# A change to a kernel

A Trainium2 kernel in raw Bass. Each change is traced through the code before it is run; then its result is given, and at the end why.

## The inputs

From the reference program:

~~~python
D_MODEL = 1024
BATCH = 1
SEQ = 1024
DEPTH = 1
DEC_BATCH = 1
DEC_SEQ = 64
PAST_LEN = 256
CHUNK = 64
HEAD_DIM = 64
N_FOX_HEADS = 8
N_SWA_HEADS = 8
N_SWA_KV = 2
SWA_GROUP = N_SWA_HEADS // N_SWA_KV
WINDOW = 128
WIN_CHUNKS = WINDOW // CHUNK
Q_BLOCK = 128
FOX_W = N_FOX_HEADS * HEAD_DIM
SWA_QW = N_SWA_HEADS * HEAD_DIM
SWA_KVW = N_SWA_KV * HEAD_DIM
MIX_W = FOX_W + SWA_QW
PROJ_W = 3 * FOX_W + N_FOX_HEADS + SWA_QW + 2 * SWA_KVW
N_GROUPS = 4
EXPERTS_PER_GROUP = 8
N_EXPERTS = N_GROUPS * EXPERTS_PER_GROUP
TOP_K = 2
D_EXPERT = 128
FORGET_BIAS = 4.0
EPS = 1e-6
SCALE = HEAD_DIM ** -0.5
F32 = jnp.float32
kernel_name = 'hybrid_fox_swa_hmoe_stream_step'
_drawn_inputs = setup_inputs
def setup_inputs(seed: int = 0) -> dict:
    key = jax.random.key(seed)
    ks = jax.random.split(key, 24)
    nrm = jax.random.normal
    L = DEPTH
    return {
        'x_prompt': nrm(ks[0], (BATCH, SEQ, D_MODEL), F32),
        'x_sample': nrm(ks[1], (DEC_BATCH, DEC_SEQ, D_MODEL), F32),
        'cache_fox_k': nrm(ks[2], (L, DEC_BATCH, PAST_LEN, N_FOX_HEADS, HEAD_DIM), F32),
        'cache_fox_v': nrm(ks[3], (L, DEC_BATCH, PAST_LEN, N_FOX_HEADS, HEAD_DIM), F32),
        'cache_fox_logf': jax.nn.log_sigmoid(FORGET_BIAS + nrm(ks[4], (L, DEC_BATCH, PAST_LEN, N_FOX_HEADS), F32)),
        'cache_swa_k': nrm(ks[5], (L, DEC_BATCH, WINDOW, N_SWA_KV, HEAD_DIM), F32),
        'cache_swa_v': nrm(ks[6], (L, DEC_BATCH, WINDOW, N_SWA_KV, HEAD_DIM), F32),
        'g_mix_norm': 1.0 + 0.02 * nrm(ks[7], (L, D_MODEL), F32),
        'w_in': nrm(ks[8], (L, D_MODEL, PROJ_W), F32) * D_MODEL ** -0.5,
        'b_forget': FORGET_BIAS + 0.1 * nrm(ks[9], (L, N_FOX_HEADS), F32),
        'swa_sinks': 0.5 * nrm(ks[10], (L, N_SWA_HEADS), F32),
        'g_fox_out': 1.0 + 0.02 * nrm(ks[11], (L, FOX_W), F32),
        'g_swa_out': 1.0 + 0.02 * nrm(ks[12], (L, SWA_QW), F32),
        'w_out': nrm(ks[13], (L, MIX_W, D_MODEL), F32) * MIX_W ** -0.5,
        'g_ffn_norm': 1.0 + 0.02 * nrm(ks[14], (L, D_MODEL), F32),
        'w_router_group': nrm(ks[15], (L, D_MODEL, N_GROUPS), F32) * D_MODEL ** -0.5,
        'b_router_group': 0.01 * nrm(ks[16], (L, N_GROUPS), F32),
        'w_router_expert': nrm(ks[17], (L, D_MODEL, N_EXPERTS), F32) * D_MODEL ** -0.5,
        'b_router_expert': 0.01 * nrm(ks[18], (L, N_EXPERTS), F32),
        'w_gate': nrm(ks[19], (L, N_EXPERTS, D_MODEL, D_EXPERT), F32) * D_MODEL ** -0.5,
        'w_up': nrm(ks[20], (L, N_EXPERTS, D_MODEL, D_EXPERT), F32) * D_MODEL ** -0.5,
        'w_down': nrm(ks[21], (L, N_EXPERTS, D_EXPERT, D_MODEL), F32) * D_EXPERT ** -0.5,
        'g_final': 1.0 + 0.02 * nrm(ks[22], (D_MODEL,), F32),
    }
def setup_inputs(seed=0):
    import zlib
    import numpy as np
    out = dict(_drawn_inputs(seed))
    spreads = {}
    factors = {'g_fox_out': 2.974,
     'b_router_group': 24.112,
     'b_router_expert': 5.239,
     'g_final': 7.943,
     'g_swa_out': 6.109,
     'g_ffn_norm': 4.204}
    for name, (base, spread) in spreads.items():
        noise = np.random.default_rng([zlib.crc32(name.encode()), seed]).standard_normal(out[name].shape)
        drawn = base * np.exp(spread * noise) if base else spread * noise
        out[name] = jnp.asarray(drawn.astype(out[name].dtype))
    for name, factor in factors.items():
        out[name] = (out[name] * factor).astype(out[name].dtype)
    return out
~~~

## The kernel

This version passes the check below. Parts that the changes do not touch are left out, as marked.

~~~python
from contextlib import ExitStack
import concourse.bass as bass
import numpy as np
from concourse import mybir
F32 = mybir.dt.float32
F32R = mybir.dt.float32r
BF16 = mybir.dt.bfloat16
I32 = mybir.dt.int32
ALU = mybir.AluOpType
ACT = mybir.ActivationFunctionType
AX = mybir.AxisListType
P = 128
# ... lines 13 to 20 left out
NH = 8
# ... lines 22 to 32 left out
BIG = 1.0e30
# ... lines 34 to 39 left out
def build(nc, t):
    ctx = ExitStack()
    with ctx:
        def sb(name, shape, dt=F32):
            return ctx.enter_context(nc.sbuf_tensor(name, shape, dt))
        def sem(name):
            return ctx.enter_context(nc.semaphore(name))
# ... lines 47 to 74 left out
        sqT = [cut(big, at + u * NT * P, NT * P) for u in range(2)]
        at += 2 * NT * P
        sprob = [cut(big, at + u * 4 * P, 2, 2 * P) for u in range(2)]
# ... lines 78 to 166 left out
        identb, causal, before, onesb = (cb[:, n * P:(n + 1) * P] for n in range(4))
# ... lines 168 to 185 left out
        nm = sb("nm", [P, 16])
        rs = sb("rs", [P, 16])
# ... lines 188 to 190 left out
        over = sb("over", [1, NOVER + 1], I32)
        ps = [ctx.enter_context(nc.psum_tensor(f"ps{b}", [P, 1024], F32)) for b in range(4)]
        bank = [ps[b // 2][:, 512 * (b % 2):512 * (b % 2) + 512] for b in range(8)]
        h_dram = nc.dram_tensor("h_rows", (TOK, D), F32, kind="Internal").ap()
        y_dram = nc.dram_tensor("y_rows", (2 * TOK, D), F32, kind="Internal").ap()
        id_dram = nc.dram_tensor("id_rows", (P * NTILES, 2), I32, kind="Internal").ap()
        names = """const_in gain_in small_in wf_in cache_in kv_out w_out_in g_late_in eps_set
            square_done rms_done rstd_done xn_done xT_done xh_done xl_done wg_hi_set wg_lo_set proj_done evac_v evac_s
            lf_v lf_s c_mm c_ready wo_hi_set wo_lo_set
            pad_set aug_set kv_staged st_T st_copied_s st_copied_v qk_done nmax_done exp_done pT_a pT_b cp_a cp_b pv_done o_done recip
            s_aug s_staged s_kT s_kcp s_qT_T s_qT_cp s_qk s_nm s_nmc s_exp s_sexp s_pT s_cpv s_cps s_pv s_rc s_od
            o_stat o_rms o_rstd on_done oT_done oTh_done oTl_done om_done x2_done h_stat h_rms h_rstd h_done h_out_a h_out_b hT_done hT_copied r_done
            r_step r_exp r_mask r_mm r_id id_init id_out id_in
            pool_went idx_set dst_set g_done gT_done gT_cs gT_cv gu_done e_done ev_step hid_done hidT_done hidT_cp dn_done y_cs y_cv hg_set
            v_idx v_g v_w v_gT v_gTc v_gu v_e v_s v_hid v_hT v_hTc v_dn v_y v_out experts_done
            f_acc f_stat f_rms f_rstd f_fin f_out_a f_out_b""".split()
        s = {n: sem(n) for n in names}
        wg_in = [sem(f"wg_in{u}") for u in range(2)]
        x_in = [sem(f"x_in{u}") for u in range(2)]
        xr_in = [sem(f"xr_in{u}") for u in range(2)]
        w_in_slot = [sem(f"w_in_slot{k}") for k in range(NSLOT)]
        g_in = [sem(f"g_in{u}") for u in range(4)]
        y_out = [sem(f"y_out{u}") for u in range(2)]
        y_in = [sem(f"y_in{u}") for u in range(2)]
        x_rows = t["x_prompt"].rearrange("a s d -> (a s) d")
        xs_rows = t["x_sample"].rearrange("a s d -> (a s) d")
        w_in_dram = t["w_in"].rearrange("l (p c) n -> p (l c) n", c=C)
        def wg_cols(g):
            at_ = g * WG + (NH if g >= FOX_G else 0)
            return w_in_dram[:, :, at_:at_ + WG]
        def wg_dest(g, i):
            to, c0 = (fox_t, g * WG) if g < FOX_G else (swa_t, (g - FOX_G) * WG)
            return to[:, i, c0:c0 + WG]
        def row(ap, n):
            return ap.rearrange("(a n) -> a n", a=1).broadcast_to([P, n])
        EVAC_V, EVAC_S = 3 + (NG * NT + 1) // 2, 3 + NG * NT // 2
        STEPS = [(u, i) for u in range(2) for i in range(NT)]
        NS = len(STEPS)
        nblk = [i + 1 for i in range(NP_T)] + [1 + PAST // P]
        TWO = [i for i in range(NT) if nblk[i] > 4]
        SG = [("q", 0, 4), ("q", 4, 8), ("q", 8, 9), ("k", 0, 4), ("k", 4, 8), ("k", 8, 11)]
        SG_AT = {2: 0, 3: 1, 4: 2, 5: 3, 6: 4, 7: 5}
        SSG = [(0, 4), (4, 8), (8, 9)]
        SSG_AT = {3: 0, 5: 1, 7: 2}
        WO_AT = (4, 8, 12, 16)
        def keytile(i, b):
            return b if i < SAMPLE else [NT, NT + 1, SAMPLE][b]
        def skeytile(i, b):
            return i - 1 + b if i < SAMPLE else [NT, SAMPLE][b]
        block = ctx.enter_context(nc.Block())
        @block.sync
        def _(sp):
            sp.dma_start(x[0], x_rows[0:P, :]).then_inc(x_in[0], 16)
            sp.dma_start(g0[:, :], row(t["g_mix_norm"].rearrange("l d -> (l d)"), D)).then_inc(s["gain_in"], 16)
            sp.dma_start(cf[:, :], t["const_f"]).then_inc(s["const_in"], 16)
            sp.dma_start(wg_raw[0], wg_cols(0)).then_inc(wg_in[0], 16)
            sp.dma_start(wf_raw, w_in_dram[:, :, QKV:QKV + NH]).then_inc(s["wf_in"], 16)
            sp.dma_start(x[1], x_rows[P:2 * P, :]).then_inc(x_in[1], 16)
            small_loads = [
                (cb[:, :], t["const_b"]), (ci[:, :], t["const_i"]), (cr[:, :], t["const_r"]),
                (bf[:, :], row(t["b_forget"].rearrange("l d -> (l d)"), NH)),
                (sraw[:, :], row(t["swa_sinks"].rearrange("l d -> (l d)"), NH)),
                (br[:, 0:GRP], row(t["b_router_group"].rearrange("l d -> (l d)"), GRP)),
                (br[:, GRP:GRP + NE], row(t["b_router_expert"].rearrange("l d -> (l d)"), NE)),
                (wr_t[:, :, 0:GRP], t["w_router_group"].rearrange("l (p c) n -> p (l c) n", c=C)),
                (wr_t[:, :, GRP:GRP + NE], t["w_router_expert"].rearrange("l (p c) n -> p (l c) n", c=C)),
                (lf_t[:, NT:NK, :], t["cache_fox_logf"].rearrange("l b (t p) h -> p (l b t) h", p=P)),
                (g1[:, 0:512], row(t["g_fox_out"].rearrange("l d -> (l d)"), 512)),
                (g1[:, 512:D], row(t["g_swa_out"].rearrange("l d -> (l d)"), 512)),
            ]
            for dst, src in small_loads:
                sp.dma_start(dst, src).then_inc(s["small_in"], 16)
            with sp.Fori(1, NP_T // 2) as j:
                for u in range(2):
                    sp.wait_ge(s["xn_done"], j * 2 + (u - 1))
                    sp.dma_start(x[u], x_rows[ds(j * 2 * P + u * P, P), :]).then_inc(x_in[u], 16)
            sp.wait_ge(s["xn_done"], NT - 2)
            sp.dma_start(x[0][0:DEC, :], xs_rows).then_inc(x_in[0], 16)
            sp.wait_ge(s["xn_done"], NT)
            for g in range(1, NG):
                if g >= 2:
                    sp.wait_ge(s["proj_done"], NT * (g - 1))
                sp.dma_start(wg_raw[g % 2], wg_cols(g)).then_inc(wg_in[g % 2], 16)
            sp.wait_ge(s["evac_v"], EVAC_V)
            sp.wait_ge(s["evac_s"], EVAC_S)
            sp.dma_start(ck[:, :, 0:NH * DH], t["cache_fox_k"].rearrange("l b (t p) h d -> p (l b t) (h d)", p=P)).then_inc(s["cache_in"], 16)
            sp.dma_start(cv[:, :, :], t["cache_fox_v"].rearrange("l b (t p) h d -> p (l b t) (h d)", p=P)).then_inc(s["cache_in"], 16)
# ... lines 278 to 481 left out
        def _(act):
# ... lines 483 to 486 left out
            def norm(i, j, u):
# ... lines 488 to 492 left out
                act.activation(st[:, 2 + u:3 + u], st[:, u:u + 1], ACT.Sqrt, bias=eps[:, 0:1], scale=1.0 / D).then_inc(s["rms_done"], 1)
# ... lines 494 to 539 left out
            act.activation(lz[:, n:2 * n], lz[:, 2 * n:3 * n], ACT.Exp, scale=-1.0).then_inc(s["lf_s"], 1)
            act.wait_ge(s["lf_s"], 1)
            act.activation(lz[:, 2 * n:3 * n], lz[:, n:2 * n], ACT.Ln, bias=eps[:, 1:2]).then_inc(s["lf_s"], 1)
            def stage_q(h6, u, gi):
                _, a, b = SG[gi]
                act.wait_ge(s["st_T"], h6 + (gi + 1))
                act.activation(qT[u][0:DH + 1, a * P:b * P], bank[7][0:DH + 1, 0:(b - a) * P], ACT.Copy, scale=SCALE).then_inc(s["st_copied_s"], 1)
            act.wait_ge(s["aug_set"], 4)
            for gi in range(3):
                stage_q(0, 0, gi)
            def fexp(it, k):
                u, i = STEPS[k]
                n = nblk[i] * P
                act.wait_ge(s["nmax_done"], it * NS + (k + 1))
                if k >= 1:
                    act.wait_ge(s["pT_a"], it * NS + max(k - 1, 1))
                act.activation(prob[k % 2][:, 0:n], ps[k % 2][:, 0:n], ACT.Exp, bias=nm[:, k % 2:k % 2 + 1],
                               accum_out=rs[:, k % 4:k % 4 + 1]).then_inc(s["exp_done"], 1)
            def copy_b(it, k):
                u, i = STEPS[k]
                n = nblk[i] * P
                if n > 512:
                    seen = sum(nblk[STEPS[m][1]] > 4 for m in range(k + 1))
                    act.wait_ge(s["pT_b"], it * 2 * len(TWO) + seen)
                    act.wait_ge(s["pv_done"], it * NS + (k - 1))
                    act.activation(probT[k % 2][:, 512:n], bank[5][:, 0:n - 512], ACT.Copy).then_inc(s["cp_b"], 1)
            with act.Fori(0, NH // 2) as it:
                fexp(it, 0)
                for k in range(NS):
                    u, i = STEPS[k]
                    if k + 1 < NS:
                        fexp(it, k + 1)
                    if i in SG_AT and SG_AT[i] < 3:
                        stage_q(it * 12 + 6 * (u + 1), 1 - u, SG_AT[i])
                    copy_b(it, k)
            def stage_sq(g3, u, gi):
                a, b = SSG[gi]
                act.wait_ge(s["s_qT_T"], g3 + (gi + 1))
                act.activation(sqT[u][:, a * P:b * P], bank[7][:, 0:(b - a) * P], ACT.Copy, scale=SCALE).then_inc(s["s_qT_cp"], 1)
            for gi in range(3):
                stage_sq(0, 0, gi)
            def sexp(it, k):
                u, i = STEPS[k]
                lo = P if i == 0 else 0
# ... lines 584 to 594 stand in the diff
                    act.wait_ge(s["s_pT"], it * NS + (k + 1))
                    if k > 1:
                        act.wait_ge(s["s_pv"], it * NS + (k - 1))
                    act.activation(sprobT[1][:, 0:n], bank[5][:, 0:n], ACT.Copy).then_inc(s["s_cps"], 1)
            with act.Fori(0, 2) as it:
                sexp(it, 0)
                for k in range(NS):
                    u, i = STEPS[k]
                    if k + 1 < NS:
                        sexp(it, k + 1)
                    if i in SSG_AT:
                        stage_sq(it * 6 + 3 * (u + 1), 1 - u, SSG_AT[i])
                    scopy(it, k)
                    if k in WO_AT:
                        act.wait_ge(s["w_out_in"], 16)
                        c = it * (C // 2) + WO_AT.index(k)
                        act.activation(w_out_h[:, ds(c, 1), :].rearrange("p a n -> p (a n)"), fox[:, ds(c * D + w_out_at, D)],
                                       ACT.Copy).then_inc(s["wo_hi_set"], 1)
            act.wait_ge(s["s_od"], 2 * NS + 1)
            def norm_o(i, u):
                if not (isinstance(i, int) and i < 2):
                    act.wait_ge(s["oT_done"], i * 2 - 2)
                for v in range(2):
                    act.activation(on[u][:, 512 * v:512 * v + 512], o_all[:, ds(i, 1), 512 * v:512 * v + 512].rearrange("p a n -> p (a n)"),
                                   ACT.Square, accum_out=st[:, 2 * u + v:2 * u + v + 1]).then_inc(s["o_stat"], 1)
                act.wait_ge(s["o_stat"], i * 2 + 2)
                act.activation(st[:, 4 + 2 * u:6 + 2 * u], st[:, 2 * u:2 * u + 2], ACT.Sqrt, bias=eps[:, 0:1], scale=2.0 / D).then_inc(s["o_rms"], 1)
            def high_o(i, u):
                if not (isinstance(i, int) and i < 2):
                    act.wait_ge(s["om_done"], i - 1)
                for b in range(2):
                    act.wait_ge(s["oT_done"], i * 2 + (b + 1))
                    act.activation(oTh[u][:, 4 * b:4 * b + 4, :], bank[b].rearrange("p (c k) -> p c k", c=4), ACT.Copy).then_inc(s["oTh_done"], 1)
            def norm_h(i, u):
                act.wait_ge(s["x2_done"], i * 2 + 2)
                if not (isinstance(i, int) and i < 2):
                    act.wait_ge(s["hT_done"], i * 2 - 2)
                    act.wait_ge(s["h_out_b" if u else "h_out_a"], (i - u) * 8)
                act.activation(hh[u], o_all[:, ds(i, 1), :].rearrange("p a n -> p (a n)"), ACT.Square,
                               accum_out=st[:, 12:13]).then_inc(s["h_stat"], 1)
                act.wait_ge(s["h_stat"], i + 1)
                act.activation(st[:, 13:14], st[:, 12:13], ACT.Sqrt, bias=eps[:, 0:1], scale=1.0 / D).then_inc(s["h_rms"], 1)
# ... lines 637 to 660 left out
            act.activation(rt["eqg"], rt["lg"], ACT.Exp).then_inc(s["r_exp"], 1)
            act.wait_ge(s["r_exp"], 3)
            act.activation(small["e21"], small["m2"], ACT.Exp).then_inc(s["r_exp"], 1)
            def copy_gT(tt, u):
                act.wait_ge(s["gT_done"], tt * 2 + 1)
                if not (isinstance(tt, int) and tt < 2):
                    act.wait_ge(s["gu_done"], tt - 1)
                act.activation(hgT[u][:, 0:4, :], bank[0].rearrange("p (c k) -> p c k", c=4), ACT.Copy).then_inc(s["gT_cs"], 1)
            def gate_exp(tt, u):
# ... lines 670 to 672 left out
                act.activation(ex["e"][u], bank[2 + u][:, 0:FE], ACT.Exp, scale=-1.0).then_inc(s["e_done"], 1)
# ... lines 674 to 683 left out
            def estep(tt, u, last=2):
                if last >= 1:
                    gate_exp(tt + 1, 1 - u)
                copy_hid(tt, u)
                if last >= 2:
                    copy_gT(tt + 2, u)
                copy_y(tt, u)
            copy_gT(0, 0)
            copy_gT(1, 1)
# ... lines 693 to 701 left out
            with act.Fori(0, NOVER) as k:
                with act.If(k < n_over):
# ... lines 704 to 706 left out
                    act.activation(ex["e"][0], bank[2][:, 0:FE], ACT.Exp, scale=-1.0).then_inc(s["v_e"], 1)
# ... lines 708 to 712 left out
            def norm_f(i, u, rows):
# ... lines 714 to 719 left out
                act.activation(st[0:rows, 2 + u:3 + u], st[0:rows, u:u + 1], ACT.Sqrt, bias=eps[0:rows, 0:1], scale=1.0 / D).then_inc(s["f_rms"], 1)
# ... lines 721 to 727 left out
        def _(dve):
# ... lines 729 to 733 left out
            dve.sem_inc(s["s_od"], 1)
# ... lines 735 to 814 left out
                dve.wait_ge(s["st_T"], h6 + (gi + 1))
                dve.tensor_copy(kT[u][0:DH + 1, a * P:b * P], bank[7][0:DH + 1, 0:(b - a) * P]).then_inc(s["st_copied_v"], 1)
            for gi in range(3, 6):
                stage_k(0, 0, gi)
            def fmax(it, k):
                n = nblk[STEPS[k][1]] * P
                dve.wait_ge(s["qk_done"], it * NS + (k + 1))
                dve.tensor_reduce(nm[:, k % 2:k % 2 + 1], ps[k % 2][:, 0:n], AX.X, ALU.max, negate=True).then_inc(s["nmax_done"], 1)
            def copy_a(it, k):
                n = min(nblk[STEPS[k][1]] * P, 512)
                dve.wait_ge(s["pT_a"], it * NS + (k + 1))
                dve.tensor_copy(probT[k % 2][:, 0:n], bank[4][:, 0:n]).then_inc(s["cp_a"], 1)
            def fnorm(it, k):
                u, i = STEPS[k]
                dve.reciprocal(rc[:, k % 2:k % 2 + 1], rs[:, k % 4:k % 4 + 1]).then_inc(s["recip"], 1)
                dve.wait_ge(s["recip"], it * NS + (k + 1))
                dve.wait_ge(s["pv_done"], it * NS + (k + 1))
                dve.tensor_scalar(o_all[:, i, ds(it * 2 * DH + u * DH, DH)], bank[6][:, (k % 2) * DH:(k % 2) * DH + DH],
                                  rc[:, k % 2:k % 2 + 1], None, ALU.mult).then_inc(s["o_done"], 1)
            with dve.Fori(0, NH // 2) as it:
                fmax(it, 0)
                for k in range(NS):
                    u, i = STEPS[k]
                    if k + 1 < NS:
                        fmax(it, k + 1)
                    if i in SG_AT and SG_AT[i] >= 3:
                        stage_k(it * 12 + 6 * (u + 1), 1 - u, SG_AT[i])
                    copy_a(it, k)
                    if k >= 1:
                        fnorm(it, k - 1)
                fnorm(it, NS - 1)
            pairs = sraw[:, :].rearrange("p (v g) -> p g v", v=2)
            dve.tensor_copy(sink[:, :].rearrange("p (g v) -> p g v", v=2), pairs)
            dve.tensor_scalar(nsink[:, :].rearrange("p (g v) -> p g v", v=2), pairs, -1.0, None, ALU.mult).then_inc(s["s_aug"], 1)
            dve.wait_ge(s["s_aug"], 1)
            dve.memset(skT[0][DH:P, :], 0.0).then_inc(s["s_aug"], 1)
            dve.memset(skT[1][0:DH, :], 0.0).then_inc(s["s_aug"], 1)
            for gi, (a, b) in enumerate([(0, 4), (4, 8), (8, 10)]):
                dve.wait_ge(s["s_kT"], gi + 1)
                dve.tensor_copy(skT[0][0:DH, a * P:b * P], bank[4 + gi % 2][0:DH, 0:(b - a) * P])
                dve.tensor_copy(skT[1][DH:P, a * P:b * P], bank[4 + gi % 2][DH:P, 0:(b - a) * P]).then_inc(s["s_kcp"], 1)
# ... lines 856 to 867 stand in the diff
                dve.tensor_tensor(nm[:, a:a + 2], nm[:, 12:14], nsink[:, ds(g2, 2)], ALU.min).then_inc(s["s_nmc"], 1)
                dve.wait_ge(s["s_nmc"], n + 2)
                dve.tensor_tensor(nm[:, q:q + 2], nm[:, a:a + 2], sink[:, ds(g2, 2)], ALU.add).then_inc(s["s_nm"], 1)
            def scopy(it, k):
                if k % 2 == 0:
                    n = 2 * P if STEPS[k][1] == 0 else 4 * P
                    dve.wait_ge(s["s_pT"], it * NS + (k + 1))
                    dve.tensor_copy(sprobT[0][:, 0:n], bank[4][:, 0:n]).then_inc(s["s_cpv"], 1)
            def snorm(it, k):
                u, i = STEPS[k]
                a, q = 4 + 2 * (k % 3), 10 + 2 * (k % 3)
                n = it * NS * 2 + 2 * k
                dve.wait_ge(s["s_sexp"], it * NS + (k + 1))
                dve.tensor_tensor(rc[:, 2:4], rs[:, a:a + 2], rs[:, q:q + 2], ALU.add).then_inc(s["s_rc"], 1)
                dve.wait_ge(s["s_rc"], n + 1)
                dve.reciprocal(rc[:, 4:6], rc[:, 2:4]).then_inc(s["s_rc"], 1)
                dve.wait_ge(s["s_rc"], n + 2)
                dve.wait_ge(s["s_pv"], it * NS + (k + 1))
                o = o_all[:, i, :].rearrange("p (b g d) -> p b g d", g=4, d=DH)[:, 2:4, ds(it * 2 + u, 1), :]
                dve.tensor_tensor(o.rearrange("p b g d -> p b (g d)"),
                                  bank[6][:, (k % 2) * P:(k % 2) * P + P].rearrange("p (v d) -> p v d", v=2),
# ... lines 889 to 897 stand in the diff
                    if k in WO_AT:
                        c = it * (C // 2) + WO_AT.index(k)
                        dve.wait_ge(s["wo_hi_set"], c + 1)
                        dve.tensor_tensor(w_out_l[:, ds(c, 1), :].rearrange("p a n -> p (a n)"), fox[:, ds(c * D + w_out_at, D)],
                                          w_out_h[:, ds(c, 1), :].rearrange("p a n -> p (a n)").bitcast(F32),
                                          ALU.subtract).then_inc(s["wo_lo_set"], 1)
                snorm(it, NS - 1)
            dve.wait_ge(s["s_od"], 2 * NS + 1)
            def scale_o(i, u):
                dve.wait_ge(s["o_rms"], i + 1)
                dve.reciprocal(st[:, 8 + 2 * u:10 + 2 * u], st[:, 4 + 2 * u:6 + 2 * u]).then_inc(s["o_rstd"], 1)
                dve.wait_ge(s["o_rstd"], i + 1)
                for v in range(2):
                    cols = slice(512 * v, 512 * v + 512)
                    dve.scalar_tensor_tensor(out=on[u][:, cols], in0=o_all[:, ds(i, 1), cols].rearrange("p a n -> p (a n)"),
                                             scalar=st[:, 8 + 2 * u + v:9 + 2 * u + v], in1=g1[:, cols],
                                             op0=ALU.mult, op1=ALU.mult).then_inc(s["on_done"], 1)
            def add_x(i, j, u):
                dve.wait_ge(xr_in[u], j * 16 + 16)
                dve.wait_ge(s["om_done"], i + 1)
                dve.wait_ge(s["on_done"], i * 2 + 2)
                for v in range(2):
                    cols = slice(512 * v, 512 * v + 512)
                    dve.tensor_tensor(o_all[:, ds(i, 1), cols].rearrange("p a n -> p (a n)"), bank[2 + 2 * u + v], xr[u][:, cols],
                                      ALU.add).then_inc(s["x2_done"], 1)
            def scale_h(i, u):
                dve.wait_ge(s["h_rms"], i + 1)
                dve.reciprocal(st[:, 14:15], st[:, 13:14]).then_inc(s["h_rstd"], 1)
                dve.wait_ge(s["h_rstd"], i + 1)
                dve.scalar_tensor_tensor(out=hh[u], in0=o_all[:, ds(i, 1), :].rearrange("p a n -> p (a n)"),
                                         scalar=st[:, 14:15], in1=g0[:, :], op0=ALU.mult, op1=ALU.mult).then_inc(s["h_done"], 1)
            def low_o(i, u):
                if not (isinstance(i, int) and i < 2):
                    dve.wait_ge(s["om_done"], i - 1)
                for b in range(2):
                    dve.wait_ge(s["oTh_done"], i * 2 + (b + 1))
                    dve.tensor_tensor(oTl[u][:, 4 * b:4 * b + 4, :], bank[b].rearrange("p (c k) -> p c k", c=4),
                                      oTh[u][:, 4 * b:4 * b + 4, :].bitcast(F32), ALU.subtract).then_inc(s["oTl_done"], 1)
            for i in range(3):
                scale_o(i, i % 2)
# ... lines 938 to 1014 left out
            link(dve.tensor_copy(rt["q"].rearrange("p t e -> p (t e)"), qi))
            link(dve.tensor_scalar(rt["tmp"], rt["rank"], float(NTILES), None, ALU.mult))
            link(dve.scalar_tensor_tensor(out=rt["tmp"], in0=rt["q"], scalar=float(1 - P * NTILES), in1=rt["tmp"],
                                          op0=ALU.mult, op1=ALU.add))
            link(dve.tensor_tensor(rt["pos"], rt["tmp"], iota[:, None, :].to_broadcast([P, NT, NE]), ALU.add))
            link(dve.tensor_scalar(rt["q"], rt["q"], 1.0, None, ALU.min))
            link(dve.tensor_tensor(rt["tmp"], rt["q"], nov[:, 5, None, :].to_broadcast([P, NT, NE]), ALU.mult))
            link(dve.tensor_tensor(rt["pos"], rt["pos"], rt["tmp"], ALU.add))
            link(dve.tensor_scalar(small["m0"], valid, float(-SKIP), float(SKIP), ALU.mult, ALU.add))
            for c, oh in enumerate(("oh1", "oh2")):
                link(dve.tensor_tensor(rt[oh], rt[oh], rt["pos"], ALU.mult))
                link(dve.tensor_reduce(small["p1"], rt[oh], AX.X, ALU.add))
                link(dve.tensor_tensor(dest[:, :].rearrange("p (t c) -> p t c", c=2)[:, :, c], small["p1"], small["m0"], ALU.add))
            dve.sem_inc(s["r_mask"], 1)
            link(dve.tensor_tensor(ovc, incl[:, None, :].to_broadcast([P, NOVER, NE]),
                                   iota[:, 0:NOVER, None].to_broadcast([P, NOVER, NE]), ALU.is_le))
            link(dve.tensor_reduce(ovf, ovc, AX.X, ALU.add))
            link(dve.tensor_scalar(ovf, ovf, float(NE - 1), None, ALU.min))
            link(dve.tensor_copy(over[0:1, 1:NOVER + 1], ovf[0:1, :]))
            link(dve.tensor_copy(over[0:1, 0:1], incl[0:1, NE - 1:NE]))
            dve.sem_inc(s["r_mask"], 1)
            def copy_gT(tt, u):
                dve.wait_ge(s["gT_done"], tt * 2 + 2)
                if not (isinstance(tt, int) and tt < 2):
                    dve.wait_ge(s["gu_done"], tt - 1)
                dve.tensor_copy(hgT[u][:, 4:8, :], bank[1].rearrange("p (c k) -> p c k", c=4)).then_inc(s["gT_cv"], 1)
            def gate(tt, u):
                dve.wait_ge(s["e_done"], tt + 1)
                dve.tensor_scalar(ex["s"][u], ex["e"][u], 1.0, None, ALU.add).then_inc(s["ev_step"], 1)
                dve.wait_ge(s["ev_step"], tt * 3 + 1)
                dve.reciprocal(ex["r"][u], ex["s"][u]).then_inc(s["ev_step"], 1)
                dve.wait_ge(s["ev_step"], tt * 3 + 2)
                dve.tensor_tensor(ex["a"][u], ex["r"][u], bank[2 + u][:, 0:FE], ALU.mult).then_inc(s["ev_step"], 1)
                dve.wait_ge(s["ev_step"], tt * 3 + 3)
                dve.tensor_tensor(ex["hid"][u], ex["a"][u], bank[2 + u][:, FE:2 * FE], ALU.mult).then_inc(s["hid_done"], 1)
            def copy_y(tt, u):
                dve.wait_ge(s["dn_done"], tt + 1)
                if not (isinstance(tt, int) and tt < 2):
                    dve.wait_ge(y_out[u], (tt - u) * 8)
                dve.tensor_copy(yo[u][:, 512:D], bank[5]).then_inc(s["y_cv"], 1)
            copy_gT(0, 0)
            copy_gT(1, 1)
            gate(0, 0)
            def estep(tt, u, last=2):
                if last >= 1:
                    gate(tt + 1, 1 - u)
                if last >= 2:
                    copy_gT(tt + 2, u)
                copy_y(tt, u)
            estep(0, 0)
            estep(1, 1)
            with dve.Fori(1, NE // 2 - 1) as j:
                for u in range(2):
                    estep(j * 2 + u, u)
            estep(NE - 2, 0, 1)
            estep(NE - 1, 1, 0)
            n_over = dve.value_load(over[0:1, 0:1], min_val=0, max_val=NOVER)
            with dve.Fori(0, NOVER) as k:
                with dve.If(k < n_over):
                    dve.wait_ge(s["v_gT"], k * 2 + 2)
                    dve.tensor_copy(hgT[0][:, 4:8, :], bank[1].rearrange("p (c k) -> p c k", c=4)).then_inc(s["v_gTc"], 1)
                    dve.wait_ge(s["v_e"], k + 1)
                    dve.tensor_scalar(ex["s"][0], ex["e"][0], 1.0, None, ALU.add).then_inc(s["v_s"], 1)
                    dve.wait_ge(s["v_s"], k * 3 + 1)
                    dve.reciprocal(ex["r"][0], ex["s"][0]).then_inc(s["v_s"], 1)
                    dve.wait_ge(s["v_s"], k * 3 + 2)
                    dve.tensor_tensor(ex["a"][0], ex["r"][0], bank[2][:, 0:FE], ALU.mult).then_inc(s["v_s"], 1)
                    dve.wait_ge(s["v_s"], k * 3 + 3)
                    dve.tensor_tensor(ex["hid"][0], ex["a"][0], bank[2][:, FE:2 * FE], ALU.mult).then_inc(s["v_hid"], 1)
                    dve.wait_ge(s["v_dn"], k + 2)
                    dve.tensor_copy(yo[0][:, 512:D], bank[5]).then_inc(s["v_y"], 1)
            def add_y(i, j, u, rows):
                dve.wait_ge(y_in[u], j * 32 + 32)
                o = o_all[0:rows, ds(i, 1), :].rearrange("p a n -> p (a n)")
                dve.scalar_tensor_tensor(out=o, in0=ya[u][0:rows, :], scalar=wgt[0:rows, ds(i, 1)], in1=o,
                                         op0=ALU.mult, op1=ALU.add).then_inc(s["f_acc"], 1)
                dve.wait_ge(s["f_acc"], i * 2 + 1)
                dve.scalar_tensor_tensor(out=o, in0=yb[u][0:rows, :], scalar=wgt[0:rows, ds(i + NT, 1)], in1=o,
                                         op0=ALU.mult, op1=ALU.add).then_inc(s["f_acc"], 1)
            def scale_f(i, u, rows):
                dve.wait_ge(s["f_rms"], i + 1)
                dve.reciprocal(st[0:rows, 4 + u:5 + u], st[0:rows, 2 + u:3 + u]).then_inc(s["f_rstd"], 1)
                dve.wait_ge(s["f_rstd"], i + 1)
                dve.scalar_tensor_tensor(out=fin[u][0:rows, :], in0=o_all[0:rows, ds(i, 1), :].rearrange("p a n -> p (a n)"),
                                         scalar=st[0:rows, 4 + u:5 + u], in1=g1[0:rows, :],
                                         op0=ALU.mult, op1=ALU.mult).then_inc(s["f_fin"], 1)
            dve.wait_ge(s["g_late_in"], 32)
            add_y(0, 0, 0, P)
            with dve.Fori(0, NP_T // 2 - 1) as j:
                add_y(j * 2 + 1, j, 1, P)
                scale_f(j * 2, 0, P)
                add_y(j * 2 + 2, j + 1, 0, P)
# ... lines 1107 to 1113 left out
        def _(pe):
# ... lines 1115 to 1173 left out
            def fqk(it, k):
# ... lines 1175 to 1187 left out
                for at_, k0, w in spans:
                    pe.matmul(ps[k % 2][:, at_:at_ + w], q, kT[u][:, k0:k0 + w], start=(at_ % 512 == 0), stop=False,
                              skip_group_check=True)
                pe.matmul(ps[k % 2][:, dg:dg + P], identb, causal, start=False, stop=True,
# ... lines 1192 to 1218 left out
                        v = fox_t[:, m, ds(it * 2 * DH + (2 * NH * DH + u * DH), DH)]
                    else:
                        v = cv[:, m - NT, ds(it * 2 * DH + u * DH, DH)]
                    mm = pe.matmul(bank[6][:, (k % 2) * DH:(k % 2) * DH + DH], probT[k % 2][:, b * P:(b + 1) * P], v,
                                   start=(b == 0), stop=(b == nb - 1))
                mm.then_inc(s["pv_done"], 1)
            with pe.Fori(0, NH // 2) as it:
                fqk(it, 0)
                for k in range(NS):
                    u, i = STEPS[k]
                    if k + 1 < NS:
                        fqk(it, k + 1)
                    if i in SG_AT:
                        stage(it * 2 + (u + 2), None, it * 6 + 3 * (u + 1), SG_AT[i])
                    ftrans(it, k)
                    if k >= 1:
                        fpv(it, k - 1)
                fpv(it, NS - 1)
            pe.wait_ge(s["o_done"], 4 * NS + 1)
            for gi, (a, b) in enumerate([(0, 4), (4, 8), (8, 10)]):
                if gi == 2:
                    pe.wait_ge(s["s_kcp"], 1)
                for m in range(a, b):
                    src = swa_t[:, m, NH * DH:NH * DH + 2 * DH] if m < NT else skv[:, 0:2 * DH]
                    mm = pe.transpose(bank[4 + gi % 2][:, (m - a) * P:(m - a + 1) * P], src, ident)
                mm.then_inc(s["s_kT"], 1)
            def s_stage(g1_, c3, gi):
                a, b = SSG[gi]
                if gi == 0:
                    pe.wait_ge(s["s_staged"], g1_)
                if not (isinstance(c3, int) and c3 + gi == 0):
                    pe.wait_ge(s["s_qT_cp"], c3 + gi)
                for m in range(a, b):
                    mm = pe.transpose(bank[7][:, (m - a) * P:(m - a + 1) * P], sqst[:, m, :], ident)
                mm.then_inc(s["s_qT_T"], 1)
            for gi in range(3):
                s_stage(1, 0, gi)
            pe.wait_ge(s["s_kcp"], 3)
            pe.wait_ge(s["s_aug"], 3)
            def sqk(it, k):
# ... lines 1259 to 1275 stand in the diff
                pe.wait_ge(s["s_exp"], it * NS * 2 + 2 * (k + 1))
                if k >= 2:
                    pe.wait_ge(s["s_cps"] if k % 2 else s["s_cpv"], it * (NS // 2) + k // 2)
                n = 0
                for v in range(2):
                    for b in range(1 if i == 0 else 0, 2):
                        mm = pe.transpose(bank[4 + k % 2][:, n * P:(n + 1) * P], sprob[k % 2][:, v, b * P:(b + 1) * P], ident)
                        n += 1
                mm.then_inc(s["s_pT"], 1)
            def spv(it, k):
                u, i = STEPS[k]
                if k % 2 == 0:
                    pe.wait_ge(s["s_cpv"], it * (NS // 2) + (k // 2 + 1))
                else:
                    pe.wait_ge(s["s_cps"], it * (NS // 2) + (k // 2 + 1))
                pe.wait_ge(s["s_od"], it * NS + (k + 1))
                n = 0
                for v in range(2):
                    for b in range(1 if i == 0 else 0, 2):
                        m = skeytile(i, b)
                        val = swa_t[:, m, NH * DH + (2 + v) * DH:NH * DH + (3 + v) * DH] if m < NT else skv[:, (2 + v) * DH:(3 + v) * DH]
                        mm = pe.matmul(bank[6][:, (k % 2) * P + v * DH:(k % 2) * P + (v + 1) * DH],
                                       sprobT[k % 2][:, n * P:(n + 1) * P], val,
                                       start=(b == (1 if i == 0 else 0)), stop=(b == 1))
                        n += 1
# ... lines 1301 to 1310 stand in the diff
                    if k >= 1:
                        spv(it, k - 1)
                spv(it, NS - 1)
            def transpose_o(i, u):
                pe.wait_ge(s["on_done"], i * 2 + 2)
                if not isinstance(i, int) or i >= 3:
                    pe.wait_ge(s["hT_copied"], i * 2 - 4)
                elif i > 0:
                    pe.wait_ge(s["oTl_done"], i * 2)
                for c in range(C):
                    mm = pe.transpose(bank[c // 4][:, (c % 4) * P:(c % 4) * P + P], on[u][:, c * P:(c + 1) * P], ident)
                    if c % 4 == 3:
                        mm.then_inc(s["oT_done"], 1)
            def out_proj(i, u):
                pe.wait_ge(s["oTl_done"], i * 2 + 2)
                if not (isinstance(i, int) and i < 2):
                    pe.wait_ge(s["x2_done"], i * 2 - 2)
                for n in range(2):
                    mm = three_passes(bank[2 + 2 * u + n], (lambda c: oTh[u][:, c, :], lambda c: oTl[u][:, c, :]),
                                      (lambda c: w_out_h[:, c, 512 * n:512 * n + 512], lambda c: w_out_l[:, c, 512 * n:512 * n + 512]))
                mm.then_inc(s["om_done"], 1)
            def transpose_h(i, u, last):
                pe.wait_ge(s["h_done"], i + 1)
                pe.wait_ge(s["oTl_done"], last * 2 + 2)
                if not (isinstance(i, int) and i < 1):
                    pe.wait_ge(s["hT_copied"], i * 2)
                src = hh[u].rearrange("p (k c) -> p c k", c=C)
                for c in range(C):
                    mm = pe.transpose(bank[c // 4][:, (c % 4) * P:(c % 4) * P + P], src[:, c, :], ident)
                    if c % 4 == 3:
                        mm.then_inc(s["hT_done"], 1)
            def router(i):
                pe.wait_ge(s["hT_copied"], i * 2 + 2)
                for c in range(C):
                    mm = pe.matmul(bank[6][:, ds(i * (GRP + NE), GRP + NE)], hhT[:, c, :], wr_t[:, c, :],
                                   start=(c == 0), stop=(c == C - 1))
                mm.then_inc(s["r_done"], 1)
            def ostep(i, u, more=True):
                if not (isinstance(i, int) and i == NT - 1):
                    out_proj(i + 1, 1 - u)
                if not (isinstance(i, int) and i == 0):
# ... lines 1352 to 1355 left out
            pe.wait_ge(s["s_od"], 2 * NS + 1)
# ... lines 1357 to 1416 left out
            def estep(tt, j4, k, last=2):
                if last >= 1:
                    gu(tt + 1, j4 + (k + 1) // NSLOT, (k + 1) % NSLOT)
                hd(tt, k)
                if last >= 2:
# ... lines 1422 to 1456 left out
def constants():
# ... lines 1458 to 1465 left out
    bias = np.where(seen[:, None, :], -slope[None, :, None] * dist[:, None, :], -BIG)
    bias = bias.reshape(P, 2, 4, 2 * P).transpose(0, 2, 1, 3).reshape(P, 2 * NH * P)
    const_b = np.concatenate([np.eye(P), causal, r[:, None] < r[None, :], np.ones((P, P)), bias], axis=1).astype(mybir.dt.np(BF16))
# ... lines 1469 to 1488 left out
~~~

## The check

Each version is built for the chip and then run in the instruction-level simulator with its race detector on. The run must end, and the outputs must be finite and agree with the reference within bounds. A version can fail by a data race, a semaphore race, a deadlock, NaN or inf, wrong values, a read of memory that it has not written, or a refusal by the build. The simulator fills memory that was never written with NaN and refuses most reads of bytes that still belong to an earlier tile.

## Change 1, to the kernel above

~~~diff
--- before.py
+++ after.py
@@ -584,11 +584,13 @@
                 act.wait_ge(s["s_nm"], it * NS + (k + 1))
                 if k >= 1:
                     act.wait_ge(s["s_pT"], it * NS + max(k - 1, 1))
+                if k >= 3:
+                    act.wait_ge(s["s_od"], it * NS + (k - 1))
                 for v in range(2):
-                    act.activation(sprob[k % 2][:, v, lo:2 * P], ps[k % 2][:, v * 256 + lo:v * 256 + 256], ACT.Exp,
-                                   bias=nm[:, 4 + 2 * (k % 2) + v:5 + 2 * (k % 2) + v],
+                    act.activation(sprob[k % 2][:, v, lo:2 * P], bank[k % 3][:, v * 256 + lo:v * 256 + 256], ACT.Exp,
+                                   bias=nm[:, 2 * (k % 3) + v:1 + 2 * (k % 3) + v],
                                    accum_out=rs[:, 4 + 2 * (k % 3) + v:5 + 2 * (k % 3) + v]).then_inc(s["s_exp"], 1)
-                act.activation(rs[:, 10 + 2 * (k % 3):12 + 2 * (k % 3)], nm[:, 8 + 2 * (k % 2):10 + 2 * (k % 2)], ACT.Exp).then_inc(s["s_sexp"], 1)
+                act.activation(rs[:, 10 + 2 * (k % 3):12 + 2 * (k % 3)], nm[:, 6 + 2 * (k % 3):8 + 2 * (k % 3)], ACT.Exp).then_inc(s["s_sexp"], 1)
             def scopy(it, k):
                 if k % 2:
                     n = 2 * P if STEPS[k][1] == 0 else 4 * P
@@ -856,12 +858,12 @@
             def smax(it, k):
                 u, i = STEPS[k]
                 lo = P if i == 0 else 0
-                a, q = 4 + 2 * (k % 2), 8 + 2 * (k % 2)
+                a, q = 2 * (k % 3), 6 + 2 * (k % 3)
                 n = it * NS * 2 + 2 * k
                 dve.wait_ge(s["s_qk"], it * NS + (k + 1))
-                if k >= 2:
-                    dve.wait_ge(s["s_sexp"], it * NS + (k - 1))
-                dve.tensor_reduce(nm[:, 12:14], ps[k % 2][:, 0:512].rearrange("p (v n) -> p v n", v=2)[:, :, lo:256],
+                if k >= 3:
+                    dve.wait_ge(s["s_sexp"], it * NS + (k - 2))
+                dve.tensor_reduce(nm[:, 12:14], bank[k % 3].rearrange("p (v n) -> p v n", v=2)[:, :, lo:256],
                                   AX.X, ALU.max, negate=True).then_inc(s["s_nmc"], 1)
                 dve.wait_ge(s["s_nmc"], n + 1)
                 g2 = it * 4 + 2 * u
@@ -889,9 +891,10 @@
                                   rc[:, 4:6, None].to_broadcast([P, 2, DH]), ALU.mult).then_inc(s["s_od"], 1)
             with dve.Fori(0, 2) as it:
                 smax(it, 0)
+                smax(it, 1)
                 for k in range(NS):
-                    if k + 1 < NS:
-                        smax(it, k + 1)
+                    if k + 2 < NS:
+                        smax(it, k + 2)
                     scopy(it, k)
                     if k >= 1:
                         snorm(it, k - 1)
@@ -1259,17 +1262,17 @@
                 u, i = STEPS[k]
                 if i == 0:
                     pe.wait_ge(s["s_qT_cp"], it * 6 + 3 * (u + 1))
-                if k >= 2:
-                    pe.wait_ge(s["s_exp"], it * NS * 2 + 2 * (k - 1))
+                if k >= 3:
+                    pe.wait_ge(s["s_exp"], it * NS * 2 + 2 * (k - 2))
                 for v in range(2):
                     for b in range(1 if i == 0 else 0, 2):
                         m = skeytile(i, b)
-                        pe.matmul(ps[k % 2][:, v * 256 + b * P:v * 256 + (b + 1) * P], sqT[u][:, i * P:(i + 1) * P],
+                        pe.matmul(bank[k % 3][:, v * 256 + b * P:v * 256 + (b + 1) * P], sqT[u][:, i * P:(i + 1) * P],
                                   skT[v][:, m * P:(m + 1) * P], start=(v == 0 and b == (1 if i == 0 else 0)), stop=False,
                                   skip_group_check=True)
                 lo = P if i == 0 else 0
                 bias = alibi[:, ds(it * 4 * 256 + u * 2 * 256, 512)].rearrange("p (v n) -> p v n", v=2)[:, :, lo:256]
-                pe.matmul(ps[k % 2][:, 0:512].rearrange("p (v n) -> p v n", v=2)[:, :, lo:256], identb, bias,
+                pe.matmul(bank[k % 3].rearrange("p (v n) -> p v n", v=2)[:, :, lo:256], identb, bias,
                           start=False, stop=True, skip_group_check=True).then_inc(s["s_qk"], 1)
             def strans(it, k):
                 u, i = STEPS[k]
@@ -1301,10 +1304,11 @@
                 mm.then_inc(s["s_pv"], 1)
             with pe.Fori(0, 2) as it:
                 sqk(it, 0)
+                sqk(it, 1)
                 for k in range(NS):
                     u, i = STEPS[k]
-                    if k + 1 < NS:
-                        sqk(it, k + 1)
+                    if k + 2 < NS:
+                        sqk(it, k + 2)
                     if i in SSG_AT:
                         s_stage(it * 2 + (u + 2), it * 6 + 3 * (u + 1), SSG_AT[i])
                     strans(it, k)
~~~

### Trace

1. The diff, hunk by hunk.
 - ACT `sexp`: adds a wait on `s_od` for k >= 3. The score source becomes `bank[k % 3]`, the bias moves to `nm` columns 2*(k%3)+v, and the sink exponent reads `nm` columns from 6+2*(k%3). `rs` columns are unchanged.
 - DVE `smax`: a = 2*(k%3), q = 6+2*(k%3). The `s_sexp` wait becomes k >= 3 with value k-2. It reads `bank[k % 3]`.
 - DVE loop: `smax(it, 1)` joins the prologue, and the body runs `smax(it, k + 2)`.
 - PE `sqk`: the `s_exp` wait becomes k >= 3 with 2*(k-2). It writes `bank[k % 3]`.
 - PE loop: `sqk(it, 1)` joins the prologue. `sqk(it, k + 2)` stands before `s_stage` and `strans`.

2. Constants. The prompt has 1024/128 = 8 tiles and the sample adds one. `SSG = [(0, 4), (4, 8), (8, 9)]` agrees with NT = 9. `STEPS` lists u outside and i inside, so NS = 18, k = 0..8 is u = 0 and k = 9..17 is u = 1, with STEPS[9] = (1, 0).

3. Banks. `bank[0]` and `bank[1]` are the halves of ps[0], and `bank[2]` is the low half of ps[1]. Do they meet another user? Transposes use banks 4 and 5, value products bank 6, staging bank 7. Bank 1 last held fox scores, and PE passes `pe.wait_ge(s["o_done"], 4 * NS + 1)` before this phase. Each view is 512 fp32, which is one 2 KiB bank. `start` is true only on the first matmul of a bank's group, and the others use disjoint columns whose bits it cleared, as the Trainium skill (PSUM) requires. The bank choice is sound.

4. Reuse of a score bank. sqk(3) writes bank 0 and waits for `s_exp` >= 2, the two exponentials of step 0. sqk(10) waits for 16, steps 0..7, and its bank 1 last held step 7. sqk(17) waits for 30, steps 0..14, and bank 2 last held step 14. Each exponential follows `s_nm`, hence the maximum's read as well. For it = 1, the first three writes come after strans(0, 17), which waited for all 36 exponentials of the trip. No overlap here.

5. `nm` columns. The maxima occupy 0..5, the sink differences 6..11, the scratch 12..13, all inside 16. smax(3) overwrites slot 0 after `s_sexp` >= 1, which is incremented by the last reader, sexp(0). smax(17) waits for 15, so sexp(14) is done. Columns 0 and 1 were fox maxima, whose ACT readers precede the `pv_done` that `fnorm` waits on. Scratch 12..13 is read by the `min`, whose `s_nmc` increment DVE waits for before the next reduce. These close.

6. `rs` slots. smax(k) now runs in DVE trip k-2, before snorm(k-3) in that trip, so `s_nm` no longer protects `rs`. Does the added wait cover it? `dve.sem_inc(s["s_od"], 1)` starts the count at 1, and snorm(j) brings it to it*NS + j + 2. For j = k-3 that is it*NS + k - 1, exactly the new threshold. At k = 3 it is 2, snorm(0). At it = 1 with k < 3, `s_nm` follows snorm(0, 17) on DVE, which already waited on `s_rc`. Covered.

7. Can the new ACT wait form a cycle? sexp(k+1) in ACT trip k needs snorm(k-2). That needs spv(k-2) in PE trip k-1, after sqk(k+1) and strans(k-1). sqk(k+1) needs sexp(k-2) and strans(k-1) needs sexp(k-1), both issued earlier on ACT. spv(k-2) needs scopy(k-2), also earlier. On DVE, smax(k+1) and scopy(k-1) need only those PE steps. This wait makes no cycle by itself.

8. The other wait inside `sqk` is on the staged queries: `if i == 0: pe.wait_ge(s["s_qT_cp"], it * 6 + 3 * (u + 1))`. Is it still satisfiable with the lookahead of two? The prologue `stage_sq` calls bring `s_qT_cp` to 3. sqk(0, 0) asks for 3 and passes. sqk(0, 1) has i = 1 and no such wait.

9. During u = 0 the three groups for u = 1 are staged by `SSG_AT = {3: 0, 5: 1, 7: 2}`. PE trip 3 stages group 0 and ACT copies it, giving 4. Trip 5 gives 5. The last group belongs to trip 7 and would give 6.

10. PE trip k = 7, it = 0. The first statement is `sqk(it, k + 2)`, that is sqk(0, 9), with (u, i) = (1, 0). Its wait is 0*6 + 3*2 = 6, while the count stands at 5. The missing increment comes from ACT's `stage_sq(3, 1, 2)`, which first runs `act.wait_ge(s["s_qT_T"], g3 + (gi + 1))` = 6. The sixth `s_qT_T` increment is at the end of `s_stage(2, 3, 2)` on PE, called by `if i in SSG_AT` in trip 7, after sqk(0, 9) in the same PE stream.

11. Could something else supply the sixth increment? The printed lines increment `s_qT_cp` only in `stage_sq`, and `s_qT_T` only in `s_stage`. PE cannot pass its own unsatisfied wait to reach the later transpose. In the earlier order sqk(9) was issued in trip 8, after that staging. The two-step lookahead moves it ahead.

12. The rest of the machine at that point. ACT reaches trip 7 and stops at `stage_sq` or before it. DVE in trip 7 calls smax(0, 9), which waits for `s_qk` >= 10, the count sqk(9) would produce. All three stay stopped.

13. Weighing. Bank, `nm` and `rs` rotations and the new `s_od` threshold hold. The stop in PE trip 7 of the first outer iteration is met on every schedule, because it depends only on one engine's program order and a count of 5 against 6. The forecast is a hang before any output of this phase is complete.

Verdict before the run: it deadlocks (chance of passing: 2 in 100).

### Result

The version deadlocked.

~~~text
DeadlockException: Deadlock detected!
simulate(): machine quiescent with 6 timeline(s) still parked — deadlock:
  Core 0: ACT waits for PE, PE waits for ACT.
  The program has branches, so an instruction said to be still to come may never run.
  Core 0: ACT is stuck at I-1529 (Activation, kernel.py:578): s_qT_T (Sem147) is 5 and must be >= 6. PE I-5740 (Matmult, kernel.py:1255) adds 1 on each pass of its loop, and PE is stuck in that loop at I-5837; 5 more instructions would add to it.
  Core 0: PE is stuck at I-5837 (EventSemaphore, just before kernel.py:1270): s_qT_cp (Sem148) is 5 and must be >= 6. ACT I-1467 (Activation, kernel.py:578) adds 1 on each pass of its loop, and ACT is stuck in that loop at I-1529; 5 more instructions would add to it.
  Core 0: DVE is stuck at I-2987 (EventSemaphore, just before kernel.py:866): s_qk (Sem149) is 9 and must be >= 10. PE I-5654 (Matmult, kernel.py:1275) adds 1 on each pass of its loop, and PE is stuck in that loop at I-5837; 17 more instructions would add to it.
  Core 0: PL is stuck at I-7252 (FusedRegOps, just before kernel.py:397): s_qT_T (Sem147) is 5 and must be >= 6. PE I-5740 (Matmult, kernel.py:1255) adds 1 on each pass of its loop, and PE is stuck in that loop at I-5837; 5 more instructions would add to it.
  Core 0: SP is stuck at I-152 (DMACopy, kernel.py:303): s_pv (Sem157) is 6 and must be >= 36. PE I-5702 (Matmult, kernel.py:1300) adds 1 on each pass of its loop, and PE is stuck in that loop at I-5837; 17 more instructions would add to it.
~~~

## Trying a fix

Step 10 found it: PE is parked with `s_qT_cp` 5 of 6, ACT with `s_qT_T` 5 of 6. DVE's `s_qk` 9 of 10 follows. `SSG_AT` must put group 2 before trip 7; fox looks ahead only one step, so `SG_AT` stays.

~~~diff
--- before.py
+++ after.py
@@ -232,5 +232,5 @@
         SG_AT = {2: 0, 3: 1, 4: 2, 5: 3, 6: 4, 7: 5}
         SSG = [(0, 4), (4, 8), (8, 9)]
-        SSG_AT = {3: 0, 5: 1, 7: 2}
+        SSG_AT = {2: 0, 4: 1, 6: 2}
         WO_AT = (4, 8, 12, 16)
         def keytile(i, b):
~~~

PE trip 6 now transposes group 2 before trip 7 asks for 6, and ACT trip 6 copies it without needing `sqk(it, 9)`. The totals stay 3 + 6 per outer trip. The overwritten `sqT[1 - u]` was last read by scores issued before those transposes, at k = 2 and k = 11 alike. The remaining risk is a left-out Pool wait tied to the old staging trips, or a race that the hang hid; both look unlikely. Chance of passing: 90 in 100.

The patched version passed the check.

The run confirms that the hang is gone with all of change 1 kept, and bears out the forecast; the patched version was not run on a chip. The patch cures the fault, gives up no part of the lookahead and adds no wait. "`SSG_AT` must put group 2 before trip 7" is false: `s_stage` ahead of `sqk(it, k + 2)` inside PE trip 7 would also break the cycle. The remark on Pool rests on left-out lines.

## Why change 1 failed

The rule comes from the code: a wait cannot be met by an increment that itself needs an instruction standing after the wait in the same engine's stream. Here the increment is ACT's, and it needs the PE transpose behind PE's wait. Before the change, the first u = 1 scores were issued in trip 8, after the staging. A chip would hang too, since semaphores and program order are the same there.

The trace in hindsight. The forecast was right, and for the real cause. Steps 8 to 11 decided it, and step 12 gave DVE's wait correctly.

One sentence of step 7 is too narrow: `smax(k + 1)` needs more than PE steps, since for k >= 2 it also waits for `s_sexp` >= it * NS + (k - 1), which `sexp(k - 2)` brings about. ACT issues that earlier, so the conclusion of the step stands.

In step 3, "the others use disjoint columns" holds only among the score matmuls. The closing bias matmul of `sqk`, with `identb`, covers all their columns and is meant to add onto them, so the bank choice stands.

The first run settles the hang. That the `bank[k % 3]`, `nm` and `rs` rotations and the `s_od` threshold are clean in the simulator is supported by the patched version, which keeps them and passed. Step 3 rested on code that stands partly in left-out lines for the last users of the banks.

To carry over. When a software pipeline is given one more step of lookahead, recheck every wait inside the advanced stage against increments that need, directly or through another engine, an instruction now standing later in the waiting engine's own stream, above all at the step where the operand set changes (here k = 9).
